# A change to a kernel

A Trainium2 kernel in Tile. Each change is traced through the code before it is run; then its result is given, and at the end why.

## The inputs

From the reference program:

~~~python
D_MODEL = 2048
BATCH = 1
SEQ = 256
DEPTH = 1
GRID_W = 64
CTX_LEN = 256
EPS = 1e-6
ATT_HEADS = 16
ATT_KV_HEADS = 4
ATT_GROUP = ATT_HEADS // ATT_KV_HEADS
ATT_HEAD_DIM = 128
ATT_WIDTH = ATT_HEADS * ATT_HEAD_DIM
ATT_KV_WIDTH = ATT_KV_HEADS * ATT_HEAD_DIM
WINDOW = 128
Q_BLOCK = 128
ROPE_BASE = 10000.0
HG_HEADS = 16
HG_EXPAND = 128
HG_HEAD_V = 128
HG_FDIM = HG_HEADS * HG_EXPAND
HG_VDIM = HG_HEADS * HG_HEAD_V
CHUNK = 64
LB_REST_INIT = 1.5
N_BRANCH = 2
OFF_ATT_Q = 0
OFF_ATT_K = OFF_ATT_Q + ATT_WIDTH
OFF_ATT_V = OFF_ATT_K + ATT_KV_WIDTH
OFF_ATT_G = OFF_ATT_V + ATT_KV_WIDTH
OFF_HG_Q = OFF_ATT_G + ATT_WIDTH
OFF_HG_FF = OFF_HG_Q + HG_FDIM
OFF_HG_FB = OFF_HG_FF + HG_FDIM
OFF_HG_I = OFF_HG_FB + HG_FDIM
OFF_HG_G = OFF_HG_I + HG_VDIM
OFF_MERGE = OFF_HG_G + HG_VDIM
IN_COLS = OFF_MERGE + N_BRANCH * D_MODEL
kernel_name = 'hybrid_hgrn2_swa_sink_block'
_drawn_inputs = setup_inputs
def setup_inputs(seed: int = 0) -> dict:
    key = jax.random.key(seed)
    ks = jax.random.split(key, 17)
    f32 = jnp.float32
    nrm = lambda k, shape: jax.random.normal(k, shape, dtype=f32)
    return {
        'x': nrm(ks[0], (BATCH, SEQ, D_MODEL)),
        'c': nrm(ks[1], (BATCH, D_MODEL)),
        'ctx': nrm(ks[2], (BATCH, CTX_LEN, D_MODEL)),
        'c_ctx': nrm(ks[3], (D_MODEL,)),
        'w_ada': nrm(ks[4], (DEPTH, D_MODEL, 3 * D_MODEL)) * (0.5 * D_MODEL ** -0.5),
        'b_ada': nrm(ks[5], (DEPTH, 3 * D_MODEL)) * 0.02,
        'norm_gain': 1.0 + 0.02 * nrm(ks[6], (DEPTH, D_MODEL)),
        'w_in': nrm(ks[7], (DEPTH, D_MODEL, IN_COLS)) * D_MODEL ** -0.5,
        'b_merge': nrm(ks[8], (DEPTH, N_BRANCH, D_MODEL)) * 0.02,
        'lb_logits_fwd': (0.1 * nrm(ks[9], (DEPTH + 1, HG_FDIM))).at[-1].add(LB_REST_INIT),
        'lb_logits_bwd': (0.1 * nrm(ks[10], (DEPTH + 1, HG_FDIM))).at[-1].add(LB_REST_INIT),
        'hgrn_norm_gain': 1.0 + 0.02 * nrm(ks[11], (DEPTH, HG_VDIM)),
        'w_o_hgrn': nrm(ks[12], (DEPTH, HG_VDIM, D_MODEL)) * HG_VDIM ** -0.5,
        'sink_logits': nrm(ks[13], (DEPTH, ATT_HEADS)) * 0.5,
        'w_o_attn': nrm(ks[14], (DEPTH, ATT_WIDTH, D_MODEL)) * ATT_WIDTH ** -0.5,
        'w_out': nrm(ks[15], (DEPTH, D_MODEL, D_MODEL)) * D_MODEL ** -0.5,
        'final_norm_gain': 1.0 + 0.02 * nrm(ks[16], (D_MODEL,)),
    }
def setup_inputs(seed=0):
    import zlib
    import numpy as np
    out = dict(_drawn_inputs(seed))
    spreads = {}
    factors = {'ctx': 6.502,
     'c_ctx': 3.121,
     'b_ada': 5.965,
     'norm_gain': 8.0,
     'b_merge': 21.596,
     'lb_logits_fwd': 2.936,
     'lb_logits_bwd': 2.984,
     'hgrn_norm_gain': 39.943,
     'sink_logits': 8.0,
     'final_norm_gain': 8.418}
    for name, (base, spread) in spreads.items():
        noise = np.random.default_rng([zlib.crc32(name.encode()), seed]).standard_normal(out[name].shape)
        drawn = base * np.exp(spread * noise) if base else spread * noise
        out[name] = jnp.asarray(drawn.astype(out[name].dtype))
    for name, factor in factors.items():
        out[name] = (out[name] * factor).astype(out[name].dtype)
    return out
~~~

## The kernel

This version passes the check below. Parts that the changes do not touch are left out, as marked.

~~~python
from contextlib import ExitStack
import concourse.bass as bass
import concourse.tile as tile
from concourse import mybir
from concourse._compat import with_exitstack
F32 = mybir.dt.float32
F32R = mybir.dt.float32r
U8 = mybir.dt.uint8
AF = mybir.ActivationFunctionType
ALU = mybir.AluOpType
PSUM = bass.MemoryType.PSUM
P = 128
D = 2048
T = 256
KT = D // P
HD = 128
EPS = 1e-6
NEG = -3.0e38
PRIO = 100000
C_Q, C_K, C_V, C_G = 0, 2048, 2560, 3072
C_HQ, C_FF, C_FB, C_HI, C_HG = 5120, 7168, 9216, 11264, 13312
C_MA, C_MB = 15360, 17408
K_ID = 0
K_COS = 128
K_SIN = K_COS + 2 * HD
K_TRI = K_SIN + 2 * HD
K_END = K_TRI + 2 * P
LEVELS = (1, 2, 4, 8, 16, 32, 64)
@with_exitstack
def block_kernel(ctx: ExitStack, tc: tile.TileContext, x, c, cx, c_ctx, w_ada, b_ada, norm_gain, w_in,
                 b_merge, lb_f, lb_b, hg_gain, w_oh, sink, w_oa, w_out, fin_gain, cst, msk, out):
    nc = tc.nc
    pe, act, dve, pool = nc.tensor, nc.scalar, nc.vector, nc.gpsimd
    def pl(name, bufs=1, **kw):
        return tc.tile_pool(name=name, bufs=bufs, **kw)
    few = ctx.enter_context(pl("few", side="right"))
    fp = ctx.enter_context(pl("fp", side="right"))
    pad = ctx.enter_context(pl("pad"))
    base = ctx.enter_context(pl("base"))
    wp = ctx.enter_context(pl("wp"))
    pj = ctx.enter_context(pl("pj", 4, space=PSUM))
    ps = ctx.enter_context(pl("ps", 1, space=PSUM))
    def row_bcast(src, n):
        return bass.AP(src.tensor, src.offset, [[0, P], [1, n]])
    def wload(w, row0, nk, col0, ncol, rp=None):
        raw = (rp or wp).tile([P, 1024], F32, tag="raw", name="raw", bufs=8 if rp else 4)
        rv = raw[:, : len(col0) * nk * ncol].rearrange("p (g k c) -> p g k c", g=len(col0), k=nk)
        for g, co in enumerate(col0):
            nc.sync.dma_start(rv[:, g], w[row0: row0 + nk * P, co: co + ncol].rearrange("(k p) c -> p k c", p=P))
        return raw, rv
    def wchunk(w, row0, nk, col0, ncol):
        cl = col0 if isinstance(col0, tuple) else (col0,)
        raw, rv = wload(w, row0, nk, cl, ncol)
        h = wp.tile([P, 1024], F32R, tag="wh", name="wh", bufs=3)
        lo = wp.tile([P, 1024], F32R, tag="wl", name="wl", bufs=3)
        n = len(cl) * nk * ncol
        with tc.high_priority(PRIO):
            act.activation(h[:, :n], raw[:, :n], AF.Copy)
            dve.tensor_tensor(lo[:, :n], raw[:, :n], h[:, :n].bitcast(F32), op=ALU.subtract)
        parts = [(h[:, g * nk * ncol: (g + 1) * nk * ncol].rearrange("p (k c) -> p k c", k=nk),
                  lo[:, g * nk * ncol: (g + 1) * nk * ncol].rearrange("p (k c) -> p k c", k=nk)) for g in range(len(cl))]
        return parts if isinstance(col0, tuple) else parts[0]
    def mm3(o, s, m, first, last):
        pe.matmul(o, s[0], m[0], start=first, stop=False)
        pe.matmul(o, s[0], m[1], start=False, stop=False)
        pe.matmul(o, s[1], m[0], start=False, stop=last)
    def bank(name="pj"):
        return pj.tile([P, 512], F32, tag="pj", name=name)
    def proj_tok_g(w, col0, src, toks):
        banks = [bank() for _ in toks]
        for k0 in range(0, KT, 2):
            h, lo = wchunk(w, k0 * P, 2, col0, 512)
            for i, t in enumerate(toks):
                for j in range(2):
                    mm3(banks[i], src(k0 + j, t), (h[:, j, :], lo[:, j, :]), k0 + j == 0, k0 + j == KT - 1)
            yield len(toks) * 6 * 512
        return banks
    def result(g):
        while True:
            try:
                next(g)
            except StopIteration as e:
                return e.value
    def proj_tok(*a):
        return result(proj_tok_g(*a))
    def proj_col_chunk(banks, ch, k0, ntok, nk=4, j0=0):
        h, lo = ch
        for i in range(2):
            cs = slice(i * P, (i + 1) * P)
            for j in range(j0, j0 + nk):
                kt = k0 + j
                mm3(banks[i][:, :ntok], (h[:, j, cs], lo[:, j, cs]), (xH[:, kt, :ntok], xL[:, kt, :ntok]),
                    kt == 0, kt == KT - 1)
    def proj_col_g(w, col0, ntok):
        banks = [bank() for _ in range(2)]
        for k0 in range(0, KT, 4):
            proj_col_chunk(banks, wchunk(w, k0 * P, 4, col0, 256), k0, ntok)
            yield 24 * ntok
        return banks
    cs = few.tile([P, K_END], F32, name="cs")
    ident = cs[:, K_ID: K_ID + P]
    mk = pad.tile([P, 8, P], U8, name="mk")
    mhalf = pad.tile([P, 8], F32, name="mhalf")
    pool.memset(mhalf, -0.5)
    xH = base.tile([P, KT, 512], F32R, tag="xH", name="xH")
    xL = base.tile([P, KT, 512], F32R, tag="xL", name="xL")
    cols = pad.tile([P, P], F32, name="cols")
    lbc = pad.tile([P, 4, 16], F32, name="lbc")
    turn = [0]
    def alt():
        turn[0] ^= 1
        return f"al{turn[0] + 1}"
    def rstd_of(ss, n, rs):
        w = ss.shape[1]
        pool.tensor_scalar(rs, ss, 1.0 / n, EPS, op0=ALU.mult, op1=ALU.add)
        pool.tensor_tensor(rs, rs, mhalf[:, :w], op=ALU.pow)
    def x_st(kt, t):
        sl = slice(t * P, (t + 1) * P)
        return xH[:, kt, sl], xL[:, kt, sl]
    def contract(lhs, load, w, rp):
        pa = ps.tile([P, 512], F32, tag="al1", name="pa")
        n = w // P
        for k0 in range(0, KT, 4):
            mv = []
            for g in range(4):
                if g == len(mv):
                    mv += load(k0 + g)
                pe.matmul(pa[32 * g: 32 * g + 32, :w], lhs[:, k0 + g, :], mv[g], start=k0 == 0, stop=k0 == KT - 4,
                          tile_position=(0, 32 * g))
            yield
        part = base.tile([P, 512], F32, tag="bb", name="part", bufs=2)
        with tc.high_priority(2 * PRIO):
            act.activation(part[:, :w], pa[:, :w], AF.Copy)
        yield
        tq = ps.tile([P, 512], F32, tag="tp", name="tq")
        for q in range(n):
            pe.transpose(tq[:, q * P: (q + 1) * P], part[:, q * P: (q + 1) * P], ident)
        red = rp.tile([P, 4, 2], F32, tag="red", name="red", bufs=2)
        with tc.high_priority(2 * PRIO):
            dve.tensor_reduce(red[:, :n], tq[:, :w].rearrange("p (q g r) -> p q r g", q=n, g=4)[:, :, 0:2, :],
                              mybir.AxisListType.X, ALU.add)
        return red[:, :n]
    def gate_chunk(acc, g, k0):
        wr = wload(w_ada, k0 * P, 2, (4096 + 512 * g,), 512)[1][:, 0]
        for j in range(2):
            cc = cg[:, k0 + j: k0 + j + 1]
            if k0 + j == 0:
                dve.tensor_scalar(acc, wr[:, j, :], cc, None, op0=ALU.mult)
            else:
                dve.scalar_tensor_tensor(acc, wr[:, j, :], cc, acc, op0=ALU.mult, op1=ALU.add)
    def gate_end(acc, g):
        tq = ps.tile([P, 512], F32, tag="tp", name="tqg")
        for q in range(4):
            pe.transpose(tq[:, q * P: (q + 1) * P], acc[:, q * P: (q + 1) * P], ident)
        red = pad.tile([P, 4], F32, tag="redg", name="redg")
        dve.tensor_reduce(red, tq.rearrange("p (q k) -> p q k", q=4), mybir.AxisListType.X, ALU.add)
        gv = gcol[:, 4 * g: 4 * g + 4]
        dve.tensor_tensor(gv, red, gv, op=ALU.add)
    cg = pad.tile([P, KT], F32, name="cg")
    gcol = few.tile([P, KT], F32, name="gcol")
    biasF = few.tile([P, 6, 2], F32, name="biasF")
    raw_f = [fp.tile([P, 2, 512], F32, tag=tg, name="rawf", bufs=nb) for tg, nb in (("F0", 2), ("F1", 1), ("F0", 2))]
    with pl("st", reuse_waits="tile") as st:
        cT = st.tile([P, KT, 32], F32, name="cT")
        shT = st.tile([P, KT, 32], F32, name="shT")
        X = st.tile([P, 4, D], F32, name="X")
        rows = st.tile([48, P], F32, name="rows")
        rows2 = st.tile([80, P], F32, name="rows2")
        crow = st.tile([48, P], F32, name="crow")
        rv = lambda a: a.rearrange("(r p) -> r p", p=P)
        with tc.high_priority(3 * PRIO):
# ... lines 172 to 175 left out
            csig = st.tile([32, P], F32, name="csig")
            act.activation(csig, crow[:32], AF.Sigmoid)
            dve.tensor_tensor(crow[:32], csig, crow[:32], op=ALU.mult)
            tp = ps.tile([P, 512], F32, tag="tp", name="tp")
            pe.transpose(tp[:, :48], crow, ident[:48, :48])
            dve.tensor_copy(gcol, tp[:, 32:48])
            dve.tensor_copy(cg, tp[:, 0:16])
# ... lines 183 to 190 left out
        tp = ps.tile([P, 512], F32, tag="tp", name="tp")
# ... lines 192 to 194 left out
        ssx = st.tile([P, 4], F32, name="ssx")
        ssy = st.tile([P, 4, 4], F32, name="ssy")
        rsx = st.tile([P, 4], F32, name="rsx")
        def turn_x(i):
            for n in range(4):
                junk = base.tile([P, 512], F32, tag="sm", name="junk", bufs=3)
# ... lines 201 to 223 left out
        scl = st.tile([P, KT, 2], F32, name="scl")
        def modulation(s, k, n):
            w = n * P
            def load(kt):
                return [m[0] for m in columns(w_ada, kt, 1024 // w, (s * D + k * P,), w)]
            red = yield from contract(cT, load, w, st)
            bcol = cols[:, 16 * s + k: 16 * s + k + n].unsqueeze(2).to_broadcast([P, n, 2])
            with tc.high_priority(2 * PRIO):
                if s == 0:
                    dve.tensor_tensor(shT[:, k: k + n, 0:2], red, bcol, op=ALU.add)
                else:
# ... lines 235 to 237 left out
                    dve.tensor_tensor(mv, mv, ngc, op=ALU.mult)
        def columns(w, kt, nk, col0, ncol):
            rv_ = wload(w, kt * P, nk, col0, ncol, st)[1]
            return [[rv_[:, g, j, :] for g in range(len(col0))] for j in range(nk)]
        def halves(t):
            return [t[:, i * T: (i + 1) * T].rearrange("p (a t) -> p a t", a=2) for i in range(2)]
        def scaled(kt):
            with tc.high_priority(2 * PRIO):
                for i, (h, lo) in enumerate(zip(halves(xH[:, kt, :]), halves(xL[:, kt, :]))):
                    xv_ = X[:, 2 * i: 2 * i + 2, kt * P: (kt + 1) * P]
                    sc = scl[:, kt, i: i + 1]
                    act.activation(h, xv_, AF.Copy, scale=sc)
                    dve.scalar_tensor_tensor(lo, xv_, sc, h.bitcast(F32), op0=ALU.mult, op1=ALU.subtract)
        def shifted(kt):
            xm = base.tile([P, 512], F32, tag="sm", name="xm", bufs=3)
            with tc.high_priority(2 * PRIO):
                for i, m in enumerate(halves(xm)):
                    xv_ = X[:, 2 * i: 2 * i + 2, kt * P: (kt + 1) * P]
                    dve.tensor_scalar(m, xv_, scl[:, kt, i: i + 1], shT[:, kt, i: i + 1], op0=ALU.mult, op1=ALU.add)
                act.activation(xH[:, kt, :], xm, AF.Copy)
                dve.tensor_tensor(xL[:, kt, :], xm, xH[:, kt, :].bitcast(F32), op=ALU.subtract)
        def bounds():
            tb = ps.tile([P, 512], F32, tag="tp", name="tp")
# ... lines 261 to 263 left out
            lm = st.tile([P, 2, 16], F32, name="lm")
            le = st.tile([P, 2, 2, 16], F32, name="le")
# ... lines 266 to 273 left out
        def first_pieces(first, kts):
            for kt in kts:
                if kt % 2 == 0:
                    chs["p"] = wchunk(w_in, kt * P, 2, (C_FF, C_FB), 256)
                if kt % 4 == 0:
                    chs["q"] = wchunk(w_in, kt * P, 4, C_FF + 256, 256)
                proj_col_chunk(first[0], chs["p"][0], kt - kt % 2, 512, 1, kt % 2)
                yield
                proj_col_chunk(first[1], chs["p"][1], kt - kt % 2, 512, 1, kt % 2)
                yield
                proj_col_chunk(first[2], chs["q"], kt - kt % 4, 512, 1, kt % 4)
                yield
        def shift_bias(cols0, w, q0):
            nk = 1024 // (w * len(cols0))
            def load(kt):
                rv_ = wload(w_in, kt * P, nk, cols0, w, st)[1]
                return [rv_[:, :, j, :] if len(cols0) > 1 else rv_[:, 0, j, :] for j in range(nk)]
            n = w * len(cols0) // P
            red = yield from contract(shT, load, w * len(cols0), st)
            dve.tensor_copy(biasF[:, q0: q0 + n, :], red)
        def take(g, n):
            for _ in range(n):
                next(g, None)
        def then(*gs):
            for g in gs:
                yield from g
                yield
        UNITS = ((0, 2), (2, 4), (6, 4), (10, 4), (14, 2))
        chs = {}
        with tc.manual_schedule(engines={mybir.EngineType.PE, mybir.EngineType.SP}):
# ... lines 304 to 309 left out
            first = [(bank(), bank()), (bank(), bank()),
                     tuple(ps.tile([P, 512], F32, tag=tg, name="pf") for tg in ("o", "al2"))]
# ... lines 312 to 331 left out
            for b3, dst in zip(first, raw_f):
                for i in range(2):
                    if i:
                        dve.tensor_copy(dst[:, i, :], b3[i])
                    else:
                        act.activation(dst[:, i, :], b3[i], AF.Copy)
            last = modulation(0, 12, 4)
            add = then(shift_bias((C_FF, C_FB), 256, 0), shift_bias((C_FF + 256,), 256, 4))
            hi = proj_tok_g(w_in, C_HI, x_st, range(4))
            for k0, (g_, steps) in zip(range(0, KT, 2), ((last, 4), (last, 1), (last, 9), (add, 0), (add, 4), (add, 1),
                                                         (add, 5), (add, 1))):
                next(hi)
                take(g_, steps)
                if k0 == 4:
                    for kt in range(12, KT):
                        shifted(kt)
            bv0 = result(hi)
            take(add, 99)
            nc.sync.dma_start(cs[:, P:], cst[:, P:])
        mkf = wp.tile([P, 1024], F32, tag="raw", name="mkf", bufs=4)
# ... lines 352 to 354 left out
    def bias_row(row, n, late=None):
        bb = base.tile([P, 512], F32, tag="bb", name="bb", bufs=2)
        if late is not None:
            pool.tensor_copy(bb[:, 0:1], late)
        nc.gpsimd.dma_start(bb, row_bcast(b_merge[row: row + 1, n * 512: (n + 1) * 512], 512))
        return bb
    hp = ctx.enter_context(pl("hg", reuse_waits="tile"))
    bH = hp.tile([P, KT, T], F32R, name="bH")
    bL = hp.tile([P, KT, T], F32R, name="bL")
    zero = few.tile([P, 1], F32, name="zero")
    pool.memset(zero, 0.0)
    zeros = zero.to_broadcast([P, T])
    def forget(banks, d, h0, F, bias=None):
        for i in range(2):
            sg = base.tile([P, 512], F32, tag="sm", name="sg", bufs=3)
            if bias is None:
                act.activation(sg, banks[i], AF.Sigmoid)
            else:
                for r in range(2):
                    ts = slice(r * T, (r + 1) * T)
                    act.activation(sg[:, ts], F[:, i, ts], AF.Sigmoid, bias=biasF[:, bias + i, r: r + 1])
            dve.tensor_scalar(F[:, i, :], sg, lbc[:, 2 + d, h0 + i: h0 + i + 1],
                              lbc[:, d, h0 + i: h0 + i + 1], op0=ALU.mult, op1=ALU.add)
    def pair(g, p, grp, F, banks_q):
        h0 = 4 * g + 2 * p
        v, vc, _ = grp
        A = hp.tile([P, 4, 512], F32, tag="A", name="A")
        X2 = hp.tile([P, 2048], F32, tag="X2", name="X2")
        E = X2[:, :1024].rearrange("p (d h t) -> p d h t", d=2, h=2)
        qk = hp.tile([P, 2, 512], F32, tag="qk", name="qk")
        qT, ksum = qk[:, 0, :], qk[:, 1, :]
        Kmt = hp.tile([P, 2, 512], F32, tag="Km", name="Kmt")
        def v3(ap):
            return ap.rearrange("p (h t) -> p h t", h=2)
        for i in range(2):
            pool.memset(E[:, 0, i, T - 1: T], 1.0)
            pool.memset(E[:, 1, i, 0:1], 1.0)
            fa = F[0][:, i, T + 1: 512]
            ea = E[:, 0, i, 0: T - 1]
            rev = lambda a: bass.AP(a.tensor, a.offset + T - 2, [list(a.ap[0]), [-1, T - 1]])
            dve.tensor_tensor_scan(rev(ea), rev(fa), zeros[:, : T - 1], 1.0, ALU.mult, ALU.add)
            dve.tensor_tensor_scan(E[:, 1, i, 1:T], F[1][:, i, T: 511], zeros[:, : T - 1], 1.0, ALU.mult, ALU.add)
        for d in range(2):
            dve.scalar_tensor_tensor(E[:, d], F[d][:, :, T:512], -1.0, E[:, d], op0=ALU.add, op1=ALU.mult)
        for d in range(2):
            act.activation(v3(A[:, 3 * d, :]), F[d][:, :, 0:T], AF.Identity, scale=-1.0, bias=1.0)
        for i in range(2):
            sg = base.tile([P, 512], F32, tag="sm", name="sgq", bufs=3)
            act.activation(sg[:, :T], banks_q[i][:, :T], AF.Sigmoid)
            dve.tensor_tensor(qT[:, i * T: (i + 1) * T], banks_q[i][:, :T], sg[:, :T], op=ALU.mult)
        dve.tensor_tensor(v3(A[:, 2, :]), v3(qT), F[0][:, :, 0:T], op=ALU.mult)
        dve.tensor_tensor(v3(A[:, 1, :]), v3(qT), F[1][:, :, 0:T], op=ALU.mult)
        dve.tensor_tensor(ksum, A[:, 0, :], A[:, 3, :], op=ALU.add)
        Af = A.rearrange("p a t -> p (a t)")
        pst = list(Af.ap[0])
        def mix(a0, da, t0, nt, b):
            return bass.AP(Af.tensor, Af.offset + a0 * 512 + t0,
                           [pst, [2 * b, nt // (2 * b)], [da * 512 + b, 2], [1, b]])
        kslot = {1: Kmt[:, 0], 2: Kmt[:, 1], 4: qk[:, 0], 8: Kmt[:, 0], 16: Kmt[:, 1], 32: qk[:, 0], 64: Kmt[:, 0]}
        qslot = {2: accT[:, 1], 4: qk[:, 1], 16: accT[:, 1], 32: qk[:, 1]}
        def copies(b):
            dst = lambda a: a.rearrange("p (n two b) -> p n two b", two=2, b=b)
            act.activation(dst(kslot[b]), mix(0, 3, 0, 512, b), AF.Copy)
            if b in qslot:
                act.activation(dst(qslot[b]), mix(1, 1, 0, 512, b), AF.Copy)
        def level(al, z, b):
            for a in range(4):
                for c in range(2):
                    s0 = a * P + 64 * c
                    t0 = s0 if b < 64 else a * P + 64 * (1 - c)
                    o = al[64 * c: 64 * c + 64, z * 256 + a * 64: z * 256 + a * 64 + 64]
                    if b == 0:
                        ky, mv = ksum[:, s0: s0 + 64], qT[:, s0: s0 + 64]
                    elif b in qslot:
                        ky, mv = kslot[b][:, s0: s0 + 64], qslot[b][:, t0: t0 + 64]
                    else:
                        ky = kslot[b][:, s0: s0 + 64]
                        mv = A[:, 2 - c, t0: t0 + 64]
                        if b < 64:
                            o = o.rearrange("p (n two b) -> p n two b", two=2, b=b)
                            mv = mix(1, 1, t0, 64, b)
                    pe.matmul(o, ky, mv, start=True, stop=True, tile_position=(0, 64 * c))
        def keep(al, z, b):
            for c in range(2):
                hf = slice(64 * c, 64 * c + 64)
                tf = hf if b < 64 else slice(64 * (1 - c), 64 * (1 - c) + 64)
                src = al[hf, z * 256: z * 256 + 256].rearrange("p (a b) -> p a b", a=4)
                if b in (0, 64):
                    act.activation(AT[hf, 0:4, tf], src, AF.Copy)
                else:
                    m = mk[hf, LEVELS.index(b), tf].unsqueeze(1).to_broadcast([64, 4, 64])
                    dve.copy_predicated(AT[hf, 0:4, tf], m, src)
        tots = {}
        def grow(b):
            n2 = 512 // (2 * b)
            if b == 1:
                even = [F[d][:, :, 0:T].rearrange("p h (n two) -> p h n two", two=2)[:, :, :, 0] for d in range(2)]
                odd = [F[d][:, :, 0:T].rearrange("p h (n two) -> p h n two", two=2)[:, :, :, 1] for d in range(2)]
            else:
                tv = tots[b].rearrange("p d (n two) -> p d n two", two=2)
                even, odd = tv[:, :, :, 0], tv[:, :, :, 1]
            toff = 1024 - 2 * 512 // b
            Tn = TT[:, toff: toff + 2 * n2].rearrange("p (d n) -> p d n", d=2)
            if b == 1:
                for d in range(2):
                    for a, par, f in ((d, 0, odd[d]), (2 + d, 1, even[d])):
                        av = v3(A[:, a, :]).rearrange("p h (n two) -> p h n two", two=2)[:, :, :, par]
                        dve.tensor_tensor(av, av, f, op=ALU.mult)
                    dve.tensor_tensor(v3(Tn[:, d, :]), even[d], odd[d], op=ALU.mult)
            else:
                for a0, par, f in ((0, 0, odd), (2, 1, even)):
                    av = A[:, a0: a0 + 2, :].rearrange("p a (n two b) -> p a n two b", two=2, b=b)[:, :, :, par, :]
                    if b == 128 and a0 == 0:
                        dve.tensor_tensor(av[:, 1], av[:, 1], f[:, 1].unsqueeze(2).to_broadcast([P, n2, b]),
                                          op=ALU.mult)
                    elif b == 128:
                        dve.tensor_tensor(av[:, 0], av[:, 0], f[:, 0].unsqueeze(2).to_broadcast([P, n2, b]),
                                          op=ALU.mult)
                    else:
                        dve.tensor_tensor(av, av, f.unsqueeze(3).to_broadcast([P, 2, n2, b]), op=ALU.mult)
                if b < 128:
                    dve.tensor_tensor(Tn, even, odd, op=ALU.mult)
            tots[2 * b] = Tn
        AT = X2[:, :1024].rearrange("p (a t) -> p a t", a=8)
        TT = X2[:, 1024:]
        def al_bank():
            return ps.tile([P, 512], F32, tag=alt(), name="al")
# ... lines 482 to 488 left out
        for d in range(2):
            tw = ps.tile([P, 512], F32, tag=alt(), name="tw")
            for i in range(2):
                for s in range(2):
                    pe.transpose(tw[:, (2 * i + s) * P: (2 * i + s + 1) * P], E[:, d, i, s * P: (s + 1) * P], ident)
            act.activation(wT[:, 4 * d: 4 * d + 4, :], tw.rearrange("p (a b) -> p a b", a=4), AF.Copy)
        yield 1.0
        so = hp.tile([P, 2, 512], F32, tag="so", name="so")
        S = so[:, 0, :].rearrange("p (d h v) -> p d h v", d=2, h=2)
        sb = ps.tile([P, 512], F32, tag=alt(), name="sb")
        for d in range(2):
            for i in range(2):
                o = sb[:, (2 * d + i) * HD: (2 * d + i + 1) * HD]
                for s in range(2):
                    pe.matmul(o, wT[:, 4 * d + 2 * i + s, :], vc[:, s, (2 * p + i) * HD: (2 * p + i + 1) * HD],
                              start=s == 0, stop=s == 1)
        act.activation(so[:, 0, :], sb, AF.Copy, scale=-1.0)
        a1 = al_bank()
        level(a1, 0, 0)
        level(a1, 1, 1)
        yield 1.0
        yield 1.0
        grow(1)
        for b in (2, 4):
            copies(b)
            grow(b)
        copies(8)
        keep(a1, 0, 0)
        keep(a1, 1, 1)
        yield 2.5
        a2, a3 = al_bank(), al_bank()
        level(a2, 0, 2)
        level(a2, 1, 4)
        level(a3, 0, 8)
        for b in (8, 16, 32):
            grow(b)
            copies(2 * b)
# ... lines 526 to 538 left out
        al = ps.tile([P, 512], F32, tag="o", name="al")
        for i in range(2):
            t0, t1 = slice(i * T, i * T + P), slice(i * T + P, (i + 1) * T)
            pe.matmul(al[:, 2 * i * P: (2 * i + 1) * P], A[:, 0, t0], A[:, 2, t1], start=True, stop=True)
            pe.matmul(al[:, (2 * i + 1) * P: (2 * i + 2) * P], A[:, 3, t1], A[:, 1, t0], start=True, stop=True)
        act.activation(AT[:, 4:8, :], al.rearrange("p (a b) -> p a b", a=4), AF.Copy)
        grow(128)
        yield 1.5
        ob = ps.tile([P, 2, 2, HD], F32, tag="o", name="ob")
        for t in range(2):
            tq = slice(t * P, (t + 1) * P)
            for i in range(2):
                o = ob[:, t, i, :]
                hv = slice((2 * p + i) * HD, (2 * p + i + 1) * HD)
                ht = slice(i * T + t * P, i * T + (t + 1) * P)
                pe.matmul(o, AT[:, 2 * i + t, :], v[:, t, hv], start=True, stop=False)
                pe.matmul(o, AT[:, 4 + 2 * i + (1 - t), :], v[:, 1 - t, hv], start=False, stop=False)
                pe.matmul(o, A[:, 2, ht], S[:, 0, i, :], start=False, stop=False)
                pe.matmul(o, A[:, 1, ht], S[:, 1, i, :], start=False, stop=True)
        srs = few.tile([P, 8], F32, tag="ss", name="ss", bufs=2)
        ss, rs = srs[:, :4], srs[:, 4:]
        ot = so[:, 1, :].rearrange("p (t h v) -> p t h v", t=2, h=2)
        for t in range(2):
            for i in range(2):
                act.activation(ot[:, t, i, :], ob[:, t, i, :], AF.Square, accum_out=ss[:, 2 * t + i: 2 * t + i + 1])
        rstd_of(ss, HD, rs)
        for t in range(2):
            for i in range(2):
                dve.scalar_tensor_tensor(ot[:, t, i, :], ob[:, t, i, :], rs[:, 2 * t + i: 2 * t + i + 1],
                                         grp[2][:, t, (2 * p + i) * HD: (2 * p + i + 1) * HD],
                                         op0=ALU.mult, op1=ALU.mult)
        def turned():
            to = ps.tile([P, 2, 2, HD], F32, tag="tp", name="to")
            for i in range(2):
                for t in range(2):
                    pe.transpose(to[:, i, t, :], ot[:, t, i, :], ident)
            for i in range(2):
                h = h0 + i
                gc = cols[:, 112 + h: 113 + h]
                tv = to[:, i].rearrange("p t v -> p (t v)")
                act.activation(bH[:, h, :], tv, AF.Copy, scale=gc)
                dve.scalar_tensor_tensor(bL[:, h, :], tv, gc, bH[:, h, :].bitcast(F32), op0=ALU.mult, op1=ALU.subtract)
        done[:] = [turned]
    done = []
    def run(g):
        for _ in g:
            pass
    STEP = 24 * 512
    def weave(g, filler):
        ahead = 0
        for want in g:
            ahead -= want * STEP
            while ahead < 0:
                got = next(filler, None)
                if got is None:
                    break
                ahead += got
        run(filler)
    def alternate(g, filler, n):
        for _ in g:
            for _ in range(n):
                next(filler, None)
        run(filler)
    def token_values(bv, grp):
        v = hp.tile([P, 2, 512], F32, tag="v", name="v")
        vc = hp.tile([P, 2, 512], F32, tag="vc", name="vc")
        for t in range(4):
            to_, from_ = (v if t < 2 else vc)[:, t % 2, :], bv[t]
            if t % 2:
                dve.tensor_copy(to_, from_)
            else:
                act.activation(to_, from_, AF.Copy)
        grp[:2] = [v, vc]
    def output_gate(bg, grp):
        grp[2] = hp.tile([P, 2, 512], F32, tag="gate", name="gate")
        for t in range(2):
            sg = base.tile([P, 512], F32, tag="sm", name="sgg", bufs=3)
            act.activation(sg, bg[t], AF.Sigmoid)
            dve.tensor_tensor(grp[2][:, t, :], bg[t], sg, op=ALU.mult)
    def gates():
        for g in range(4):
            for k0 in range(0, KT, 2):
                gate_chunk(accT[:, 0, :], g, k0)
                yield
            gate_end(accT[:, 0, :], g)
        while True:
            yield
    def inputs(n, grp, res):
        g, p = divmod(n, 2)
        h0 = 2 * n
        if n == 1:
            output_gate((yield from proj_tok_g(w_in, C_HG, x_st, range(2))), grp)
        F = [raw_f[2] if h0 == 2 and d == 0 else
             fp.tile([P, 2, 512], F32, tag=f"F{d}", name=f"F{d}", bufs=2 - d) for d in range(2)]
        if h0 > 2:
            forget((yield from proj_col_g(w_in, C_FF + h0 * HD, 512)), 0, h0, F[0])
        forget((yield from proj_col_g(w_in, C_FB + h0 * HD, 512)), 1, h0, F[1])
        if p == 0:
            bv = yield from proj_tok_g(w_in, C_HI + 512 * g, x_st, range(4))
            token_values(bv, grp)
            output_gate((yield from proj_tok_g(w_in, C_HG + 512 * g, x_st, range(2))), grp)
        res[:] = [F, (yield from proj_col_g(w_in, C_HQ + h0 * HD, T))]
    def with_gates(filler):
        for got in filler:
            count[0] += got
            if count[0] >= 3 * STEP:
                count[0] -= 3 * STEP
                next(gate)
            yield got
    def merge_inputs():
        for n in range(3):
            bm = yield from proj_tok_g(w_in, C_MA + n * 512, x_st, range(2))
            y[n] = fp.tile([P, 2, 512], F32, tag="F0" if n < 2 else "F1", name="y", bufs=2 if n < 2 else 1)
            merge_gate(bm, n, 0, y[n])
    y = [None] * 4
    def merge_gate(bm, n, row, dst):
        bb = biases.pop((row, n), None)
        if bb is None:
            bb = bias_row(row, n)
        for t in range(2):
            dve.tensor_tensor(dst[:, t, :], bm[t], bb, op=ALU.add)
            act.activation(dst[:, t, :], dst[:, t, :], AF.Sigmoid)
    with tc.manual_schedule(engines={mybir.EngineType.PE}):
        accT = fp.tile([P, 2, 512], F32, tag="acc", name="acc")
        gate, count = gates(), [0]
        grps = [[None] * 3 for _ in range(4)]
        token_values(bv0, grps[0])
        res = [raw_f[:2], None]
        forget(None, 0, 0, raw_f[0], 0)
        forget(None, 1, 0, raw_f[1], 2)
        forget(None, 0, 2, raw_f[2], 4)
        res[1] = result(proj_col_g(w_in, C_HQ, T))
        for n in range(8):
            if n == 7:
                for m in range(2):
                    biases[0, m] = bias_row(0, m, res[0][0][:, 0, 0:1])
            nxt = [None] * 2
            weave(pair(n // 2, n % 2, grps[n // 2], *res),
                  with_gates(inputs(n + 1, grps[(n + 1) // 2], nxt) if n < 7 else merge_inputs()))
            res = nxt
        for f in done:
            f()
        for _ in range(33):
            next(gate)
    def b_st(kt, t):
        sl = slice(t * P, (t + 1) * P)
        return bH[:, kt, sl], bL[:, kt, sl]
    def part_a(n):
        by = proj_tok(w_oh, n * 512, b_st, range(2))
        for t in range(2):
            dve.tensor_tensor(y[n][:, t, :], by[t], y[n][:, t, :], op=ALU.mult)
    part_a(0)
    bm = proj_tok(w_in, C_MA + 3 * 512, x_st, range(2))
    y[3] = hp.tile([P, 2, 512], F32, tag="vc", name="y")
    merge_gate(bm, 3, 0, y[3])
    for n in range(1, 4):
        part_a(n)
    XH, XL = xH[:, :, T:], xL[:, :, T:]
    def k_mov(j):
        return XH[:, 2 * j: 2 * j + 2, :], XL[:, 2 * j: 2 * j + 2, :]
    def v_st(kt, j):
        r, co = 8 + 2 * kt + j // 2, (j % 2) * HD
        return XH[:, r, co: co + HD], XL[:, r, co: co + HD]
    def split(dh, dl, src, **kw):
        act.activation(dh, src, AF.Copy, **kw)
        dve.tensor_tensor(dl, src, dh.bitcast(F32), op=ALU.subtract)
    sgb = {}
    Q_TAGS = (("v", "qk"), ("gate", "so"))
    G_TAGS = ((hp, "Km"), (fp, "acc"))
    def gt_tile(j, shape, name):
        po, tg = G_TAGS[j % 2]
        return po.tile(shape, F32, tag=tg, name=name)
    at = hp
    with tc.manual_schedule(engines={mybir.EngineType.PE}):
        sk = few.tile([P, 16], F32, name="sk")
        nc.gpsimd.dma_start(sk, row_bcast(sink, 16))
        def rope(dst, src, t):
            cos = cs[:, K_COS + t * HD: K_COS + (t + 1) * HD].unsqueeze(1).to_broadcast([P, 4, HD])
            dve.tensor_tensor(dst, src.rearrange("p (h d) -> p h d", h=4), cos, op=ALU.mult)
            tmp = base.tile([P, 4, 2, 2, 32], F32, tag="bb", name="rt", bufs=2)
            sv = src.rearrange("p (h a s d) -> p h a s d", h=4, a=2, s=2)
            sn = cs[:, K_SIN + t * HD: K_SIN + (t + 1) * HD].rearrange("p (a s d) -> p a s d", a=2, s=2)
            for s in range(2):
                dve.tensor_tensor(tmp[:, :, :, s, :], sv[:, :, :, 1 - s, :],
                                  sn[:, :, s, :].unsqueeze(1).to_broadcast([P, 4, 2, 32]), op=ALU.mult)
            tf = tmp.rearrange("p h a s d -> p h (a s d)")
            dve.tensor_tensor(dst, dst, tf, op=ALU.add)
        bk = proj_tok(w_in, C_K, x_st, range(4))
        kr = at.tile([P, 4, 4, HD], F32, tag="A", name="kr")
        for t in range(4):
            if t < 2:
                rope(kr[:, t], bk[t], t)
            else:
                act.activation(kr[:, t], bk[t].rearrange("p (h d) -> p h d", h=4), AF.Copy)
        bv = proj_tok(w_in, C_V, x_st, range(4))
        for t in range(4):
            rows = slice(8 + 2 * t, 10 + 2 * t)
            split(XH[:, rows, :], XL[:, rows, :], bv[t].rearrange("p (r c) -> p r c", r=2))
        def keys():
            for t in range(4):
                tk = ps.tile([P, 512], F32, tag="tp", name="tkk")
                for j in range(4):
                    pe.transpose(tk[:, j * P: (j + 1) * P], kr[:, t, j, :], ident)
                dst = [X[:, t // 2: 8: 2, (t % 2) * P: (t % 2 + 1) * P] for X in (XH, XL)]
                split(dst[0], dst[1], tk.rearrange("p (j t) -> p j t", j=4))
                yield
        def group_in(j, st):
            bq = yield from proj_tok_g(w_in, C_Q + 512 * j, x_st, range(2))
            def turn_q(t):
                qr = base.tile([P, 4, HD], F32, tag="bb", name="qr", bufs=2)
                rope(qr, bq[t], t)
                yield
                tk = ps.tile([P, 512], F32, tag="tp", name="tkq")
                for i in range(4):
                    pe.transpose(tk[:, i * P: (i + 1) * P], qr[:, i, :], ident)
                qh, ql = [X[:, t].rearrange("p h t -> p (h t)") for X in st["q"]]
                act.activation(qh, tk, AF.Copy, scale=HD ** -0.5)
                dve.scalar_tensor_tensor(ql, tk, HD ** -0.5, qh.bitcast(F32), op0=ALU.mult, op1=ALU.subtract)
            turning = [turn_q(t) for t in range(2)]
            next(turning[0])
            st["q"] = [at.tile([P, 2, 4, P], F32R, tag=tg, name="qTa") for tg in Q_TAGS[j % 2]]
            st["g"] = gt_tile(j, [P, 4, T], "ga")
            for hf in range(2):
                bg = [bank() for _ in range(2)]
                for k0 in range(0, KT, 4):
                    proj_col_chunk(bg, wchunk(w_in, k0 * P, 4, C_G + 512 * j + 256 * hf, 256), k0, T)
                    yield
                    if (hf, k0) == (0, 4):
                        next(turning[0], None)
                    if (hf, k0) == (0, 0):
                        next(turning[1])
                    if (hf, k0) == (0, 12):
                        next(turning[1], None)
                for i in range(2):
                    sg = base.tile([P, 512], F32, tag="bb", name="sga", bufs=2)
                    act.activation(sg[:, :T], bg[i][:, :T], AF.Sigmoid)
                    dve.tensor_tensor(st["g"][:, 2 * hf + i, :], bg[i][:, :T], sg[:, :T], op=ALU.mult)
        def attend(sts):
            prs, pTs = {}, {}
            def scores(n):
                j, t, i = n // 8, n // 4 % 2, n % 4
                h = 4 * j + i
                sc = ps.tile([P, 512], F32, tag=alt(), name="sc")
                mm3(sc.rearrange("p (a k) -> p a k", a=2), [X[:, t, i, :] for X in sts[j]["q"]], k_mov(j), True, True)
                mt = sc[:, (1 - t) * P: (2 - t) * P]
                tri = cs[:, K_TRI + t * P: K_TRI + (t + 1) * P]
                mx = few.tile([P, 4], F32, tag="mx", name="mx", bufs=4)
                dve.tensor_tensor(mt, mt, tri, op=ALU.add)
                dve.tensor_reduce(mx[:, 0:1], sc, mybir.AxisListType.X, ALU.max)
                dve.tensor_scalar(mx[:, 1:2], mx[:, 0:1], sk[:, h: h + 1], -1.0, op0=ALU.max, op1=ALU.mult)
                pr = base.tile([P, 512], F32, tag="sm", name="pr", bufs=3)
                act.activation(pr, sc, AF.Exp, bias=mx[:, 1:2], accum_out=mx[:, 2:3])
                act.activation(mx[:, 3:4], sk[:, h: h + 1], AF.Exp, bias=mx[:, 1:2])
                dve.tensor_tensor(mx[:, 2:3], mx[:, 2:3], mx[:, 3:4], op=ALU.add)
                dve.reciprocal(mx[:, 2:3], mx[:, 2:3])
                act.activation(pr, pr, AF.Copy, scale=mx[:, 2:3])
                prs[n] = pr
            def turned(n):
                i = n % 4
                if i == 0:
                    pTs[n // 4] = [at.tile([P, 4, 4, P], F32R, tag=tg, name="pT") for tg in ("A", "X2")]
                pT = pTs[n // 4]
                tk = ps.tile([P, 4, P], F32, tag="tp", name="tkp")
                for q in range(4):
                    pe.transpose(tk[:, q, :], prs[n][:, q * P: (q + 1) * P], ident)
                split(pT[0][:, :, i, :], pT[1][:, :, i, :], tk)
            def values(m):
                j, t = m // 2, m % 2
                pT = pTs[m]
                ob = ps.tile([P, 512], F32, tag="o", name="oba")
                for kt in range(4):
                    mm3(ob, v_st(kt, j), [X[:, kt].rearrange("p h t -> p (h t)") for X in pT], kt == 0, kt == 3)
                br = base.tile([P, 4, P], F32, tag="bb", name="br", bufs=2)
                dve.tensor_tensor(br, ob.rearrange("p (h t) -> p h t", h=4), sts[j]["g"][:, :, t * P: (t + 1) * P],
                                  op=ALU.mult)
                hs = slice(4 * j, 4 * j + 4)
                split(bH[:, hs, t * P: (t + 1) * P], bL[:, hs, t * P: (t + 1) * P], br)
            for n in range(35):
                if n < 32:
                    with tc.high_priority(2 * PRIO):
                        scores(n)
                yield
                with tc.high_priority(2 * PRIO):
                    if n % 4 == 2 and n > 2:
                        values(n // 4 - 1)
                    if 2 <= n < 34:
                        turned(n - 2)
                yield
        def gates_b(n):
            sgb[n] = yield from proj_tok_g(w_in, C_MB + n * 512, x_st, range(2))
        def fill(sts):
            for j in range(1, 4):
                yield from group_in(j, sts[j])
            yield from gates_b(0)
            sg0 = gt_tile(0, [P, 2, 512], "sgb")
            merge_gate(sgb[0], 0, 1, sg0)
            sgb[0] = sg0
            yield from gates_b(1)
        sts = [{} for _ in range(4)]
        alternate(keys(), group_in(0, sts[0]), 2)
        alternate(attend(sts), fill(sts), 1)
    xv = [at.tile([P, D], F32, tag=tg, name="xv") for tg in ("A", "X2")]
    fg = [at.tile([P, 1024], F32, tag=tg, name="fg") for tg in Q_TAGS[0]]
    gt = [at.tile([P, 1024], F32, tag=tg, name="gt") for tg in Q_TAGS[1]]
# ... lines 843 to 845 left out
    def part_b(n):
        by = proj_tok(w_oa, n * 512, b_st, range(2))
        for t in range(2):
            yt = base.tile([P, 512], F32, tag="sm", name="yt", bufs=3)
            dve.tensor_tensor(yt, by[t], sgb[n][:, t, :], op=ALU.mult)
            dve.tensor_tensor(y[n][:, t, :], y[n][:, t, :], yt, op=ALU.add)
            tk = ps.tile([P, 4, P], F32, tag="tp", name="tky")
            for i in range(4):
                pe.transpose(tk[:, i, :], y[n][:, t, i * P: (i + 1) * P], ident)
            ks = slice(4 * n, 4 * n + 4)
            split(XH[:, ks, t * P: (t + 1) * P], XL[:, ks, t * P: (t + 1) * P], tk)
# ... lines 857 to 864 left out
    def y_st(kt, t):
        sl = slice(t * P, (t + 1) * P)
        return XH[:, kt, sl], XL[:, kt, sl]
    ones = base.tile([P, 512], F32, tag="sm", name="ones", bufs=3)[:, :P]
    pool.memset(ones, 1.0)
    for n in range(4):
        pg = ps.tile([P, 512], F32, tag="o", name="pg")
        dg = base.tile([P, 4, P], F32, tag="bb", name="dgm", bufs=2)
# ... lines 873 to 876 left out
    fin = few.tile([P, 14], F32, name="fin")
    ssf = fin[:, :10].rearrange("p (t n) -> p t n", t=2)
    rsf = fin[:, 10:12]
    def settle(t, bo, c0, width, slot, gain=True):
        cl = slice(c0, c0 + width)
        ch = slice(c0 % 1024, c0 % 1024 + width)
        ht = base.tile([P, 512], F32, tag="bb", name="ht", bufs=2)[:, :width]
        dve.tensor_tensor(ht, bo, gt[c0 // 1024][:, ch], op=ALU.mult)
        dve.tensor_tensor(xv[t][:, cl], xv[t][:, cl], ht, op=ALU.add)
        sq = base.tile([P, 512], F32, tag="sm", name="fsq", bufs=3)[:, :width]
        act.activation(sq, xv[t][:, cl], AF.Square, accum_out=ssf[:, t, slot: slot + 1])
        if gain:
            dve.tensor_tensor(xv[t][:, cl], xv[t][:, cl], fg[c0 // 1024][:, ch], op=ALU.mult)
# ... lines 890 to 894 left out
    for k0 in range(0, KT, 4):
        h, lo = wchunk(w_out, k0 * P, 4, D - 512, 256)
# ... lines 897 to 899 left out
    for k0 in range(0, KT, 4):
        raw, _ = wload(w_out, k0 * P, 4, (D - 256,), 256)
# ... lines 902 to 908 left out
        be = bank()
        for kt in range(KT):
# ... lines 911 to 948 left out
def kernel(**inputs):
# ... lines 950 to 964 left out
    for name, v in ins.items():
        v = np.ascontiguousarray(v)
        arrays[f"in_{name}_dram"] = v
        args.append(nc.dram_tensor(f"in_{name}_dram", v.shape, mybir.dt.from_np(v.dtype), kind="ExternalInput").ap())
    args.append(nc.dram_tensor("out_0_dram", (T, D), F32, kind="ExternalOutput").ap())
# ... lines 970 to 974 left out
~~~

## The check

Each version is built for the chip and then run in the instruction-level simulator with its race detector on. The run must end, and the outputs must be finite and agree with the reference within bounds. A version can fail by a data race, a semaphore race, a deadlock, NaN or inf, wrong values, a read of memory that it has not written, or a refusal by the build. The simulator fills memory that was never written with NaN and refuses most reads of bytes that still belong to an earlier tile. Tile gives a tile its slot at its first write; tiles of one tag take their slots in the order in which the code first writes them, while other ready work may be reordered; a deadlock over slots is found when the kernel is built. The race detector takes semaphore waits and drains, with what follows from them, as order. Queue order serves between TensorE's matmuls and transposes, except in the row-tile case below; on another engine it does not order a compute instruction's write after an earlier compute instruction's read, whatever the distance. It also counts as data races, when nothing orders them, two engines on one PSUM bank and 32-partition quadrant, reads included; two matmuls from different row tiles of one tiling mode into one bank and quadrant; and two Pool instructions in which different Q7 cores both read or both write the same 16 partitions, the cores being counted from each operand's start partition. A wait on an engine's compute instruction covers its earlier compute instructions. Most reads of SBUF or PSUM bytes last written under another tensor's name are refused, padding included.

## Change 1, to the kernel above

~~~diff
--- before.py
+++ after.py
@@ -91,19 +91,42 @@
                 kt = k0 + j
                 mm3(banks[i][:, :ntok], (h[:, j, cs], lo[:, j, cs]), (xH[:, kt, :ntok], xL[:, kt, :ntok]),
                     kt == 0, kt == KT - 1)
-    def proj_col_g(w, col0, ntok):
+    def proj_col_g(w, col0):
         banks = [bank() for _ in range(2)]
         for k0 in range(0, KT, 4):
-            proj_col_chunk(banks, wchunk(w, k0 * P, 4, col0, 256), k0, ntok)
-            yield 24 * ntok
+            proj_col_chunk(banks, wchunk(w, k0 * P, 4, col0, 256), k0, 512)
+            yield 24 * 512
         return banks
+    def proj_col_x_g(w, col0):
+        banks = [bank() for _ in range(2)]
+        for k0 in range(0, KT, 4):
+            h, lo = wchunk(w, k0 * P, 4, col0, 256)
+            for i in range(2):
+                cs_ = slice(i * P, (i + 1) * P)
+                for j in range(4):
+                    kt = k0 + j
+                    def both():
+                        pe.matmul(banks[i].rearrange("p (a t) -> p a t", a=2), h[:, j, cs_], xHL[:, :, kt, :T],
+                                  start=kt == 0, stop=kt == KT - 1)
+                    if kt == 0:
+                        both()
+                    pe.matmul(banks[i][:, :T], lo[:, j, cs_], xH[:, kt, :T], start=False, stop=False)
+                    if kt:
+                        both()
+            yield 24 * T
+        return banks
+    def halves_sum(bank_):
+        o = base.tile([P, 512], F32, tag="sm", name="hsum", bufs=3)
+        act.activation(o[:, :T], bank_[:, T:], AF.Copy)
+        dve.tensor_tensor(o[:, :T], bank_[:, :T], o[:, :T], op=ALU.add)
+        return o[:, :T]
     cs = few.tile([P, K_END], F32, name="cs")
     ident = cs[:, K_ID: K_ID + P]
     mk = pad.tile([P, 8, P], U8, name="mk")
     mhalf = pad.tile([P, 8], F32, name="mhalf")
     pool.memset(mhalf, -0.5)
-    xH = base.tile([P, KT, 512], F32R, tag="xH", name="xH")
-    xL = base.tile([P, KT, 512], F32R, tag="xL", name="xL")
+    xHL = base.tile([P, 2, KT, 512], F32R, tag="xHL", name="xHL")
+    xH, xL = xHL[:, 0], xHL[:, 1]
     cols = pad.tile([P, P], F32, name="cols")
     lbc = pad.tile([P, 4, 16], F32, name="lbc")
     turn = [0]
@@ -399,9 +422,10 @@
         for d in range(2):
             act.activation(v3(A[:, 3 * d, :]), F[d][:, :, 0:T], AF.Identity, scale=-1.0, bias=1.0)
         for i in range(2):
-            sg = base.tile([P, 512], F32, tag="sm", name="sgq", bufs=3)
-            act.activation(sg[:, :T], banks_q[i][:, :T], AF.Sigmoid)
-            dve.tensor_tensor(qT[:, i * T: (i + 1) * T], banks_q[i][:, :T], sg[:, :T], op=ALU.mult)
+            qs = halves_sum(banks_q[i])
+            sg = base.tile([P, 512], F32, tag="bb", name="sgq", bufs=2)
+            act.activation(sg[:, :T], qs, AF.Sigmoid)
+            dve.tensor_tensor(qT[:, i * T: (i + 1) * T], qs, sg[:, :T], op=ALU.mult)
         dve.tensor_tensor(v3(A[:, 2, :]), v3(qT), F[0][:, :, 0:T], op=ALU.mult)
         dve.tensor_tensor(v3(A[:, 1, :]), v3(qT), F[1][:, :, 0:T], op=ALU.mult)
         dve.tensor_tensor(ksum, A[:, 0, :], A[:, 3, :], op=ALU.add)
@@ -506,7 +530,6 @@
         a1 = al_bank()
         level(a1, 0, 0)
         level(a1, 1, 1)
-        yield 1.0
         yield 1.0
         grow(1)
         for b in (2, 4):
@@ -631,13 +654,13 @@
         F = [raw_f[2] if h0 == 2 and d == 0 else
              fp.tile([P, 2, 512], F32, tag=f"F{d}", name=f"F{d}", bufs=2 - d) for d in range(2)]
         if h0 > 2:
-            forget((yield from proj_col_g(w_in, C_FF + h0 * HD, 512)), 0, h0, F[0])
-        forget((yield from proj_col_g(w_in, C_FB + h0 * HD, 512)), 1, h0, F[1])
+            forget((yield from proj_col_g(w_in, C_FF + h0 * HD)), 0, h0, F[0])
+        forget((yield from proj_col_g(w_in, C_FB + h0 * HD)), 1, h0, F[1])
         if p == 0:
             bv = yield from proj_tok_g(w_in, C_HI + 512 * g, x_st, range(4))
             token_values(bv, grp)
             output_gate((yield from proj_tok_g(w_in, C_HG + 512 * g, x_st, range(2))), grp)
-        res[:] = [F, (yield from proj_col_g(w_in, C_HQ + h0 * HD, T))]
+        res[:] = [F, (yield from proj_col_x_g(w_in, C_HQ + h0 * HD))]
     def with_gates(filler):
         for got in filler:
             count[0] += got
@@ -667,7 +690,7 @@
         forget(None, 0, 0, raw_f[0], 0)
         forget(None, 1, 0, raw_f[1], 2)
         forget(None, 0, 2, raw_f[2], 4)
-        res[1] = result(proj_col_g(w_in, C_HQ, T))
+        res[1] = result(proj_col_x_g(w_in, C_HQ))
         for n in range(8):
             if n == 7:
                 for m in range(2):
@@ -759,9 +782,9 @@
             st["q"] = [at.tile([P, 2, 4, P], F32R, tag=tg, name="qTa") for tg in Q_TAGS[j % 2]]
             st["g"] = gt_tile(j, [P, 4, T], "ga")
             for hf in range(2):
-                bg = [bank() for _ in range(2)]
+                bg = proj_col_x_g(w_in, C_G + 512 * j + 256 * hf)
                 for k0 in range(0, KT, 4):
-                    proj_col_chunk(bg, wchunk(w_in, k0 * P, 4, C_G + 512 * j + 256 * hf, 256), k0, T)
+                    next(bg)
                     yield
                     if (hf, k0) == (0, 4):
                         next(turning[0], None)
@@ -769,10 +792,11 @@
                         next(turning[1])
                     if (hf, k0) == (0, 12):
                         next(turning[1], None)
-                for i in range(2):
+                for i, b in enumerate(result(bg)):
+                    gs = halves_sum(b)
                     sg = base.tile([P, 512], F32, tag="bb", name="sga", bufs=2)
-                    act.activation(sg[:, :T], bg[i][:, :T], AF.Sigmoid)
-                    dve.tensor_tensor(st["g"][:, 2 * hf + i, :], bg[i][:, :T], sg[:, :T], op=ALU.mult)
+                    act.activation(sg[:, :T], gs, AF.Sigmoid)
+                    dve.tensor_tensor(st["g"][:, 2 * hf + i, :], gs, sg[:, :T], op=ALU.mult)
         def attend(sts):
             prs, pTs = {}, {}
             def scores(n):
~~~

### Trace

1. Hunks in order.
 - `proj_col_g` loses `ntok`; it uses 512 columns and yields 24*512.
 - New `proj_col_x_g`: two `pj` banks, `wchunk` of 4 x 256, and a 512-column matmul on `xHL[:, :, kt, :T]`.
 - New `halves_sum`: one `sm` tile (bufs=3), ACT copy, DVE add.
 - `xH`, `xL` become views of one tile `xHL` [P, 2, 16, 512].
 - `pair`: each head takes an `sm` tile `hsum`, and `sgq` moves from `sm` to `bb` (bufs=2).
 - One `yield 1.0` after `level(a1, 1, 1)` is removed.
 - `inputs` and the opening code call the new generator for C_HQ.
 - `group_in`: the gate projection uses the new generator, and its result goes through `halves_sum`.

2. Arithmetic of `proj_col_x_g`. At kt=0 `both()` runs first with start=True over 2 x 256 = 512 fp32 columns, one whole 2 KiB bank. Then `lo*xH` goes to columns 0..255 with start=False and adds there, because the bits are set. At kt=7 the lo product comes first, then `both()`; both accumulate. At kt=15 lo comes first and `both()` closes with stop=True. The low half holds h·xH + lo·xH and the high half h·xL. Their sum is the three products of `mm3`. Does a late start clear anything? Only kt=0 carries start, and it is first in its bank. The Trainium skill's PSUM page says first_mm clears the bits of the whole bank in the written quadrants; here that is exactly what the matmul writes. Numbers are right.

3. Operands. The moving AP is [P, 2, 256] with outer step 16*512 = 8192 elements, below the 32768 that overflows `step_elem`, and partitions come from dim 0. The output view "p (a t)" has the same shape. `both` is a closure over h, j, kt, but it is called inside the same trip, so it binds current values. `xHL[:, 0]` and `xHL[:, 1]` keep name and bytes; writers through `xH`, `xL` write `xHL`. All 16 kt rows with :T are written before the first call, by `scaled` or `shifted` (some calls lie in left-out lines, the same ones that feed the old products). The size is 2 x 32 KiB as before.

4. `halves_sum`. ACT reads bank[:, T:] and DVE reads bank[:, :T] in the same bank. DVE also reads `o`, which ACT wrote, so DVE follows ACT by a data dependency. The DVE add has one PSUM input and one SBUF input, with output equal to the SBUF input elementwise. Legal and ordered.

5. Does `sm` hold up in `attend`? After `scores(n)`, pr(n-2), pr(n-1) and pr(n) are live. `hsum` then needs pr(n-2), freed by the transposes of `turned(n-2)`. On PE, one filler step at most precedes them. The two gate banks wait for DVE, but `pj` has four banks, so the next projection's two banks are open. `hsum` for i=1 can use hsum 0's slot or pr(n-1)'s; the PE instructions of `scores(n+1)` use the al bank of n-1, already read out. `turned(n-1)` does not need pr(n+1). It moves on.

6. Who holds `bb` while `pair` runs? `sgq` now asks for it twice per pair. For n = 0..6 the printed users of `bb` in this phase are only `sgq` itself, each tile dead after one DVE multiply; the earlier `part` tiles are consumed by then. Progress there.

7. At n=7: before `weave` starts the pair generator, the code runs `for m in range(2): biases[0, m] = bias_row(0, m, res[0][0][:, 0, 0:1])`. Each takes a `bb` tile and writes it: `pool.tensor_copy(bb[:, 0:1], late)`, then the DMA. Their readers are in `merge_gate(bm, 0, 0, y[0])` and `merge_gate(bm, 1, 0, y[1])`, reached only through `merge_inputs()`, the filler of this weave. With bufs=2 both slots are held from here until `merge_gate` 0 has executed.

8. `pair` 7 then reaches i=0: `sg = base.tile(..., tag="bb", name="sgq", bufs=2)` and `act.activation(sg[:, :T], qs, AF.Sigmoid)`. That is the third `bb` tile in code order, so it needs bias 0's slot. First writes of one tag keep code order, so it cannot go before the bias tiles.

9. When can `merge_gate` 0 run? It needs `bm`, the banks of `proj_tok_g(w_in, C_MA, x_st, range(2))`, complete after KT/2 = 8 chunks. Each chunk yields 2*6*512 = 6144, half a STEP (12288). PE is under `tc.manual_schedule(engines={mybir.EngineType.PE})`, so its order is the code's. Pair 7 emits the E transposes, then `yield 1.0`: ahead = -12288, two filler chunks, ahead = 0. Pair resumes with the sb matmuls, then `level(a1, 0, 0)`, whose operands are `ksum[:, s0: s0 + 64], qT[:, s0: s0 + 64]`. The last chunks of `bm` come after it on PE.

10. Is `qT` independent of `sgq`? No: `dve.tensor_tensor(qT[:, i * T: (i + 1) * T], qs, sg[:, :T], op=ALU.mult)`. So the cycle is:
 - `level(a1)` on PE waits for `qT`.
 - `qT` waits for `sgq`.
 - `sgq` waits for bias 0's slot.
 - That slot waits for `merge_gate` 0.
 - `merge_gate` 0 waits for bm chunks 3 to 8.
 - The last of those chunks stand behind `level(a1)` on PE.

 Before the change `sgq` was in `sm`, whose tiles turn over without PE work, so no such loop existed.

11. Could a left-out line break it? Seven lines before the `tw` loop are absent. Closing the gap would need yields worth 4.0 before `level`, where 1.0 is printed. The removed `yield 1.0` stood after `level`, so it neither helps nor harms here. The `late` copy only holds the bias writes back until F is ready; F is complete before pair 7 uses it, and same-tag order still places them ahead of `sgq`.

12. Remaining places. `group_in` calls `next(bg)` four times and then `result(bg)`, which ends the generator and returns the banks. `sga` was already in `bb`, alongside `rt`, `qr` and `br`, all short-lived; the `hsum` before it is in `sm`. No call of `proj_col_g` keeps the old third argument.

13. Weighing: the projection rewrite holds in values, banks and operands. The move of `sgq` into `bb` meets two prefetched bias tiles at n=7 and closes a slot cycle through PE's fixed order. It does not depend on timing, so the build should find a deadlock before any value is computed.

Verdict before the run: it deadlocks (chance of passing: 6 in 100).

### Result

The version deadlocked.

~~~text
DeadlockException: Deadlock detected!
Tile sgq_7038 (needed by I-7039, InstActivation from kernel.py::427) is waiting for a slot of tag 'bb' of pool 'base' (bufs=2); all of that tag's slots are held by bb_7013, bb_7016.
Tile wh_7251 (needed by I-7253, InstActivation from kernel.py::58) is waiting for a slot of tag 'wh' (without tag= or offset=, a tile's tag is its name) of pool 'wp' (bufs=3); all of that tag's slots are held by wh_7176, wh_7194, wh_7233.
Tile raw_7374 (needed by I-7375, InstDMACopy from kernel.py::49) is waiting for a slot of tag 'raw' (without tag= or offset=, a tile's tag is its name) of pool 'wp' (bufs=4); all of that tag's slots are held by raw_7249, raw_7274, raw_7292, raw_7310.
If the tiles on a line above must be live at the same time, raise bufs= for their tag or give some of them another tag.
  line 994, in kernel: with tile.TileContext(nc, schedule_with_timeline_sim=True) as tc:
~~~

## Trying a fix

Steps 7 to 10 found this fault. The sgq_7038 tile of line 427 waits for bb_7013 and bb_7016, the two bias tiles of pair 7; the wh and raw waits are weight tiles held up behind it. sgq needs a tag whose holders finish without later PE work.

~~~diff
--- before.py
+++ after.py
@@ -424,5 +424,5 @@
         for i in range(2):
             qs = halves_sum(banks_q[i])
-            sg = base.tile([P, 512], F32, tag="bb", name="sgq", bufs=2)
+            sg = base.tile([P, 512], F32, tag="sm", name="sgq", bufs=3)
             act.activation(sg[:, :T], qs, AF.Sigmoid)
             dve.tensor_tensor(qT[:, i * T: (i + 1) * T], qs, sg[:, :T], op=ALU.mult)
~~~

With `sgq` in `sm`, `qT` no longer waits for a bias tile. Each head now takes two of three `sm` slots; the second head's `sgq` can reuse the first head's slot after its multiply, which needs no later matmul. An `sgg` tile held for the old gate tile ends with the earlier pair. The space total is unchanged. The remaining risk is a later fault in `attend`, where `hsum` shares `sm` with three live `pr` tiles; the code order there appears free of a cycle. Chance of passing: 86 in 100.

The patched version passed the check.

The run confirms that the build ends and the outputs agree once `sgq` is back in `sm`; it also shows that `hsum` in `sm` beside the `pr` tiles of `attend` closes no slot cycle. The patched version was not run on a chip. The patch cures the fault. It gives up one line of the change, the move of `sgq` to `bb`. No run tested the removed `yield 1.0` or the new projection alone.

## Why change 1 failed

The deciding rule comes from the code and the message: a tile must not wait for a slot whose release lies behind its own consumer in a fixed order. Before the change `sgq` sat in `sm`, which the prefetched bias tiles do not occupy. Seven lines of `pair` before `level` are not printed; the deadlock shows that they do not let enough filler through to release a bias tile first.

On a chip. The build stops while the instructions are being ordered, so no program exists and nothing reaches a chip.

The trace in hindsight. The forecast of the trace was right, and by the real cause: steps 7 to 10, with step 9 decisive.

Step 10 is too wide in saying that the tiles of `sm` "turn over without PE work": a `pr` tile is held until its transposes in `turned`, and an `sgg` tile can wait for the old gate tile, which the pair's last products hold. At the place of `sgq` neither closes a cycle.

Step 12 is false in "all short-lived": the second `qr` is written at (0, 0) and transposed only at (0, 12), after three more chunks. No fault follows from that in the run.

Steps 3, 9 and 11 lean partly on left-out lines. Step 11's 4.0 is right; the result settles that those lines supply no escape. Step 5, `hsum` in `sm` during `attend`, was not reached by the first build; the patched version keeps that tile there and passes, as the step foretold.

To carry over. When a temporary moves to another tag, list the tiles of that tag already prefetched at every call. Where they fill all its slots, check that at least one of them can be released without work that stands behind the temporary's own consumer in a manually ordered engine's queue.
